# A change to a kernel

A Trainium2 kernel in Tile. Each change is traced through the code before it is run; then its result is given, and at the end why.

## The inputs

From the reference program:

~~~python
D_MODEL = 1024
BATCH = 1
SEQ = 512
DEPTH = 2
N_MIXERS = 2
SSM_GROUP = 16
SSM_GROUPS = D_MODEL // SSM_GROUP
SSM_STATE = 64
CONV_WIDTH = 3
FFN_HIDDEN = ((8 * D_MODEL + 3 * 256 - 1) // (3 * 256)) * 256
N_SSM_LAYERS = (DEPTH + 1) // 2
N_CONV_LAYERS = DEPTH // 2
RMS_EPS = 1e-6
DT_MIN = 1e-3
DT_MAX = 1e-1
kernel_name = "hybrid_s5_shortconv_adaln"
_drawn_inputs = setup_inputs
def setup_inputs(seed: int = 0) -> dict:
    key = jax.random.key(seed)
    ks = jax.random.split(key, 24)
    D, G, P, H, F = D_MODEL, SSM_GROUPS, SSM_STATE, SSM_GROUP, FFN_HIDDEN
    nrm = jax.random.normal
    x = nrm(ks[0], (BATCH, SEQ, D), jnp.float32)
    c = nrm(ks[1], (BATCH, D), jnp.float32)
    norm1_g = 1.0 + 0.02 * nrm(ks[2], (DEPTH, D), jnp.float32)
    norm2_g = 1.0 + 0.02 * nrm(ks[3], (DEPTH, D), jnp.float32)
    w_ada = 0.5 * D ** -0.5 * nrm(ks[4], (DEPTH, D, 6 * D), jnp.float32)
    b_ada = 0.01 * nrm(ks[5], (DEPTH, 6 * D), jnp.float32)
    n_idx = jnp.arange(P, dtype=jnp.float32)
    ssm_a_re = -0.5 + 0.01 * nrm(ks[6], (N_SSM_LAYERS, G, P), jnp.float32)
    ssm_a_im = math.pi * n_idx + 0.01 * nrm(ks[7], (N_SSM_LAYERS, G, P), jnp.float32)
    ssm_log_step = jax.random.uniform(ks[8], (N_SSM_LAYERS, G), jnp.float32,
                                      math.log(DT_MIN), math.log(DT_MAX))
    ssm_b_re = (2 * H) ** -0.5 * nrm(ks[9], (N_SSM_LAYERS, G, P, H), jnp.float32)
    ssm_b_im = (2 * H) ** -0.5 * nrm(ks[10], (N_SSM_LAYERS, G, P, H), jnp.float32)
    ssm_c_re = (2 * P) ** -0.5 * nrm(ks[11], (N_SSM_LAYERS, G, H, P), jnp.float32)
    ssm_c_im = (2 * P) ** -0.5 * nrm(ks[12], (N_SSM_LAYERS, G, H, P), jnp.float32)
    ssm_d = nrm(ks[13], (N_SSM_LAYERS, D), jnp.float32)
    ssm_w_out = D ** -0.5 * nrm(ks[14], (N_SSM_LAYERS, D, 2 * D), jnp.float32)
    conv_w_in = D ** -0.5 * nrm(ks[15], (N_CONV_LAYERS, D, 3 * D), jnp.float32)
    conv_w = CONV_WIDTH ** -0.5 * nrm(ks[16], (N_CONV_LAYERS, CONV_WIDTH, D), jnp.float32)
    conv_w_out = D ** -0.5 * nrm(ks[17], (N_CONV_LAYERS, D, D), jnp.float32)
    w_ffn_in = D ** -0.5 * nrm(ks[18], (DEPTH, D, 2 * F), jnp.float32)
    w_ffn_out = F ** -0.5 * nrm(ks[19], (DEPTH, F, D), jnp.float32)
    final_g = 1.0 + 0.02 * nrm(ks[20], (D,), jnp.float32)
    return {"x": x, "c": c, "norm1_g": norm1_g, "norm2_g": norm2_g,
            "w_ada": w_ada, "b_ada": b_ada,
            "ssm_a_re": ssm_a_re, "ssm_a_im": ssm_a_im, "ssm_log_step": ssm_log_step,
            "ssm_b_re": ssm_b_re, "ssm_b_im": ssm_b_im,
            "ssm_c_re": ssm_c_re, "ssm_c_im": ssm_c_im,
            "ssm_d": ssm_d, "ssm_w_out": ssm_w_out,
            "conv_w_in": conv_w_in, "conv_w": conv_w, "conv_w_out": conv_w_out,
            "w_ffn_in": w_ffn_in, "w_ffn_out": w_ffn_out, "final_g": final_g}
def setup_inputs(seed=0):
    import zlib
    import numpy as np
    out = dict(_drawn_inputs(seed))
    spreads = {}
    factors = {'norm1_g': 4.748,
     'norm2_g': 6.627,
     'b_ada': 3.072,
     'ssm_a_re': 64.0,
     'ssm_a_im': 51.432,
     'ssm_log_step': 58.864,
     'ssm_b_re': 64.0,
     'ssm_b_im': 64.0,
     'ssm_c_re': 64.0,
     'ssm_c_im': 64.0,
     'final_g': 8.783}
    for name, (base, spread) in spreads.items():
        noise = np.random.default_rng([zlib.crc32(name.encode()), seed]).standard_normal(out[name].shape)
        drawn = base * np.exp(spread * noise) if base else spread * noise
        out[name] = __import__('jax').numpy.asarray(drawn.astype(out[name].dtype))
    for name, factor in factors.items():
        out[name] = (out[name] * factor).astype(out[name].dtype)
    return out
~~~

## The kernel

This version passes the check below. Parts that the changes do not touch are left out, as marked.

~~~python
import math
from contextlib import ExitStack
import concourse.bass as bass
import concourse.tile as tile
from concourse import mybir
from concourse._compat import with_exitstack
F32 = mybir.dt.float32
F32R = mybir.dt.float32r
I32 = mybir.dt.int32
AF = mybir.ActivationFunctionType
ALU = mybir.AluOpType
AX = mybir.AxisListType
PSUM = bass.MemoryType.PSUM
P = 128
D = 1024
T = 512
TH = T // 2
KD = D // P
F = 2816
FP = F // 256
CH = 8
NC = T // CH
EPS = 1e-6
# ... lines 24 to 31 left out
def f32(ap):
    return ap.bitcast(F32)
class Env:
    pass
def common(tc, ctx):
# ... lines 37 to 39 left out
    e.V, e.A, e.G, e.PE, e.SP = nc.vector, nc.scalar, nc.gpsimd, nc.tensor, nc.sync
    e.cst = ctx.enter_context(tc.tile_pool(name="cst", bufs=1))
# ... lines 42 to 44 left out
    def ps(name):
        return e.pp.tile([P, 512], F32, tag="p", name=name)
    def big(name, dt=F32, pool=None):
        return (pool or e.bp).tile([P, 4096], dt, tag="big", name=name)
    def slot(shape, name, dt=F32):
        e.nslot += 1
        return e.wp.tile(shape, dt, tag=("hi", "lo")[e.nslot % 2], name=name)
    def raw(shape, name):
        return e.wp.tile(shape, F32, tag="raw", bufs=Weights.RAW, name=name)
    e.nslot, e.raw = 0, raw
    def tt(out, a, b, op, eng=None):
        (eng or e.V).tensor_tensor(out=out, in0=a, in1=b, op=op)
    e.ps, e.big, e.slot, e.tt = ps, big, slot, tt
    e.mul = lambda o, a, b, eng=None: tt(o, a, b, ALU.mult, eng)
    e.add = lambda o, a, b, eng=None: tt(o, a, b, ALU.add, eng)
    e.sub = lambda o, a, b, eng=None: tt(o, a, b, ALU.subtract, eng)
    e.stt = lambda o, a, s, b, op0, op1: e.V.scalar_tensor_tensor(out=o, in0=a, scalar=s, in1=b, op0=op0, op1=op1)
    e.ts = lambda o, a, s1, s2, op0, op1: e.V.tensor_scalar(out=o, in0=a, scalar1=s1, scalar2=s2, op0=op0, op1=op1)
    e.mm = lambda o, l, r, start, stop: e.PE.matmul(out=o, lhsT=l, rhs=r, start=start, stop=stop)
    e.tr = lambda o, i, idn: e.PE.transpose(out=o, in_=i, identity=idn)
    e.cp = lambda o, i: e.A.activation(out=o, in_=i, func=AF.Copy)
    e.vcp = lambda o, i: e.V.tensor_copy(out=o, in_=i)
    e.ident = e.cst.tile([P, P], F32, name="ident")
    e.ones1 = e.cst.tile([P, 2], F32, name="ones1")
    e.xT = e.cst.tile([P, KD, T], F32, name="xT")
    e.cvec = e.cst.tile([P, KD], F32, name="cvec")
    e.vec1 = e.cst.tile([P, 128], F32, name="vec1")
    e.vec2 = e.cst.tile([P, 40], F32, name="vec2")
# ... lines 73 to 78 left out
        self.e, self.src, self.raw, self.t, self.nd, self.np, self.pos = e, [], {}, {}, 0, 0, 0
    def add(self, w, n0, k0, k1):
        self.src.append(w[k0 * P:k1 * P, n0:n0 + 256])
# ... lines 82 to 84 left out
            t = self.e.wp.tile([P, ap.shape[0] // P, 256], F32, tag="raw", bufs=self.RAW, name=f"wr{self.nd}")
# ... lines 86 to 106 left out
class Ada:
# ... lines 108 to 111 left out
    def step(self, n=1):
        e = self.e
        self.finish()
        for _ in range(n):
            if not self.todo:
                return
            i, m, k = self.todo.pop(0)
            if k == 0:
                self.buf = e.big(f"ada{i}{m}").rearrange("p (s n) -> p s n", s=4)
            acc, r = self.buf[:, 0], self.buf[:, 1 + k % 3]
            e.SP.dma_start(out=r, in_=e.w_ada[i, k * P:(k + 1) * P, m * D:(m + 1) * D])
            if k == 0:
                e.V.tensor_scalar_mul(out=acc, in0=r, scalar1=e.cvec[:, 0:1])
            else:
                e.stt(acc, r, e.cvec[:, k:k + 1], acc, ALU.mult, ALU.add)
            if k == KD - 1:
                self.fin.append((i, m, acc))
                return
# ... lines 130 to 141 left out
def weave(*chains):
    for i in range(max(map(len, chains))):
        for c in chains:
            if i < len(c):
                c[i]()
def rsqrt_ops(e, n, src, scale):
    v, y, t = e.nst[:, 0, 0:n], e.nst[:, 1, 0:n], e.nst[:, 2, 0:n]
    ops = [lambda: e.ts(v, src, scale, EPS, ALU.mult, ALU.add),
# ... lines 150 to 155 left out
def rsqrt_small(e, n, src, scale):
    y, ops = rsqrt_ops(e, n, src, scale)
# ... lines 158 to 160 left out
def hybrid_trunk(ctx: ExitStack, tc, x, c, norm1_g, norm2_g, w_ada, b_ada,
# ... lines 162 to 166 left out
    V, A, PE, SP = e.V, e.A, e.PE, e.SP
# ... lines 168 to 176 left out
    mods, xT = e.mods, e.xT
# ... lines 178 to 219 left out
    def group(units, nk, rhs, s, tiles=None, kouter=False, hook=None, first=True, last=True):
# ... lines 221 to 223 left out
        ks = [(u, kk) for u in range(len(units[0])) for kk in range(units[0][u][0].shape[1])]
# ... lines 225 to 244 left out
    with tc.manual_schedule():
# ... lines 246 to 250 left out
        yT, tiles = ssm.run(group, getu, first)
# ... lines 252 to 265 left out
        class Norm:
# ... lines 267 to 278 left out
            def apply(self, ks):
                sl = SL[self.s]
                for k in ks:
                    t = ft("nt")[:, 0:TH]
                    e.stt(t, xT[:, k, sl], self.gs[:, k:k + 1], self.r[:, 0:TH], ALU.mult, ALU.mult)
                    A.activation(out=self.hi[:, k, sl], in_=t, func=AF.Identity, bias=self.sh[:, k:k + 1])
                    e.stt(self.lo[:, k, sl], t, self.sh[:, k:k + 1], f32(self.hi[:, k, sl]), ALU.add, ALU.subtract)
        def transition(tail, fix, gs, sh, first):
            hi = e.big("hhi", F32R).rearrange("p (k t) -> p k t", k=KD)
            lo = e.big("hlo", F32R).rearrange("p (k t) -> p k t", k=KD)
# ... lines 289 to 315 left out
        class Ffn:
            def __init__(self, i):
                self.i, self.hid, self.units = i, {}, None
            def evac(self, f, tiles, s):
                g0, g1, u0, u1 = tiles
                if f not in self.hid:
                    if f % 2 == 0:
                        self.cur = e.big(f"hid{f}", F32R).rearrange("p (f z q t) -> p f z q t", f=2, z=2, q=2)
                    self.hid[f] = self.cur[:, f % 2]
                th, tl = self.hid[f][:, 0], self.hid[f][:, 1]
                for q, (g, u) in enumerate(((g0, u0), (g1, u1))):
                    w = ft("sg")[:, 0:width(s)]
                    A.activation(out=w, in_=g[:, 0:width(s)], func=AF.Silu)
                    e.mul(w, w, u[:, 0:width(s)])
                    e.cp(th[:, q, SL[s]], w)
                    e.sub(tl[:, q, SL[s]], w, f32(th[:, q, SL[s]]))
# ... lines 332 to 350 left out
            def body(self, rhs, steps):
                for f in range(1, FP):
                    tiles = group(getu(2, 2, True), 2, rhs, 0, kouter=True)
                    self.evac(f, tiles, 0)
                    ada.step(steps)
# ... lines 356 to 367 left out
        def glu(k, pv, pg, s):
            g = ft("sg")[:, 0:width(s)]
            A.activation(out=g, in_=pg[:, 0:width(s)], func=AF.Sigmoid)
            e.mul(g, g, pv[:, 0:width(s)])
            e.stt(xT[:, k, SL[s]], g, mods[(0, 2)][:, k:k + 1], xT[:, k, SL[s]], ALU.mult, ALU.add)
            square(k, s)
        for o in range(PAIRS - 1):
# ... lines 375 to 380 left out
            ada.step(8)
# ... lines 382 to 394 left out
        W = lambda t, k: e.vec1[:, VCW + 8 * t + k:VCW + 8 * t + k + 1]
# ... lines 396 to 400 left out
        def conv_cv(k, pc, pv, s):
            if s < 2:
                cvt[k] = fp.tile([P, 10, NC], F32, tag="cv", bufs=2, name="cv")
# ... lines 404 to 407 left out
            e.cp(g, pc[:, 0:width(s)])
            e.mul(cv[:, j0:j1, :], g.rearrange("p (j c) -> p j c", c=NC),
                  pv[:, 0:width(s)].rearrange("p (j c) -> p j c", c=NC))
        def conv_rest(k, pb):
            cv = cvt.pop(k)
            V.tensor_copy(out=cv[:, 0:2, 1:NC], in_=cv[:, 8:10, 0:NC - 1])
            z = ft("nt")
            z3 = z.rearrange("p (j c) -> p j c", c=NC)
            A.activation(out=z3, in_=cv[:, 2:10, :], func=AF.Copy, scale=W(2, k))
            e.stt(z3, cv[:, 1:9, :], W(1, k), z3, ALU.mult, ALU.add)
            e.stt(z3, cv[:, 0:8, :], W(0, k), z3, ALU.mult, ALU.add)
            e.mul(z, z, pb)
            zt = zs[k // 4]
            e.cp(zt[:, 0, k % 4, :], z)
            e.sub(zt[:, 1, k % 4, :], z, f32(zt[:, 0, k % 4, :]))
        def conv_first(s, rhs, hook):
            if s == 1:
                zs[0] = e.big("z0", F32R).rearrange("p (z k t) -> p z k t", z=2, k=4)
# ... lines 426 to 430 left out
        for o in range(PAIRS):
            if o:
                if o == 2:
                    zs[1] = e.big("z1", F32R).rearrange("p (z k t) -> p z k t", z=2, k=4)
# ... lines 435 to 440 left out
            ada.step(4)
# ... lines 442 to 445 left out
        for o in range(2):
# ... lines 447 to 449 left out
            ada.step(4)
        while ada.todo:
            ada.step(8)
# ... lines 453 to 460 left out
        ov = out[0].rearrange("(c j) d -> j c d", j=CH)
        xg = {s: e.big(f"xg{s}").rearrange("p (k t) -> p k t", k=KD) for s in (1, 2)}
# ... lines 463 to 465 left out
        def fin_scale(k, s):
            A.activation(out=xg[s][:, k, 0:TH], in_=xT[:, k, SL[s]], func=AF.Copy, scale=e.vec2[:, 24 + k:25 + k])
        def fin_out(n, s):
            for b in range(2):
                yo = e.slot([P, D], "yo")
                for h in range(2):
                    ps = e.ps("yt")
                    for q in range(4):
                        e.tr(ps[:, q * P:(q + 1) * P], xg[s][:, 4 * h + q, b * P:(b + 1) * P], e.ident)
                    if h == 0:
                        A.activation(out=yo[:, 0:512], in_=ps, func=AF.Copy, scale=n.y[:, b:b + 1])
# ... lines 477 to 479 left out
                for jj in range(2):
                    (SP if jj == 0 else A).dma_start(out=ov[j0 + jj], in_=yo[jj * NC:(jj + 1) * NC, :])
# ... lines 482 to 491 left out
                n1.sums()
            fin_fix(j, t2, 2)
            if j == 2:
                fin_out(n1, 1)
        f1.tail(2, hook, t2)
        n2.sums()
        fin_out(n2, 2)
class Ssm:
    def __init__(self, e):
        self.e = e
    def run(self, group, getu, first):
        e = self.e
        with e.tc.tile_pool(name="sp", bufs=1) as sp:
            self.sp = sp
            self.loads()
# ... lines 507 to 550 stand in the diff
        V, A, G, SP = e.V, e.A, e.G, e.SP
        self.nat = sp.tile([64, 2, 64], F32, name="nat")
        self.ls = sp.tile([64, 1], F32, name="ls")
        self.crow = sp.tile([8, P], F32, name="crow")
        r128 = lambda ap: ap.rearrange("(k p) -> k p", p=P)
        SP.dma_start(out=self.nat[:, 0], in_=a["a_re"])
# ... lines 557 to 563 stand in the diff
                SP.dma_start(out=bnat[hf * 16:hf * 16 + 16, r],
                             in_=a["b"][r][hf * 32:hf * 32 + 32].rearrange("(t g) p h -> g t p h", t=2))
        xtok = e.big("xtok", pool=sp).rearrange("p (f j d) -> p f j d", f=2, j=CH)
        self.xtok = xtok
        xs = a["x"][0].rearrange("(c j) d -> c j d", j=CH)
        for hf in range(2):
            for t in range(2):
                b = hf * 2 + t
                SP.dma_start(out=xtok[t * 64:t * 64 + 64, hf], in_=xs[:, :, b * 256:b * 256 + 256])
        self.dn = sp.tile([64, P], F32, name="dn")
        V.memset(self.dn, 0.0)
        G.memset(e.ident, 0.0)
        G.affine_select(out=e.ident, in_=e.ident, compare_op=ALU.not_equal, fill=1.0, base=0, pattern=[[-1, P]],
                        channel_multiplier=1)
        V.memset(e.ones1, 1.0)
        A.dma_start(out=self.dn[:, 112:128], in_=a["d"].rearrange("(g h) -> g h", h=16))
        self.vr1 = sp.tile([P, P], F32, name="vr1")
        self.vr2 = sp.tile([32, P], F32, name="vr2")
        G.dma_start(out=self.vr2[0:16, :], in_=r128(a["b_ada"][0, 0:2 * D]))
        G.dma_start(out=self.vr2[16:24, :], in_=r128(a["norm1_g"][0]))
        G.dma_start(out=self.vr2[24:32, :], in_=r128(a["final_g"]))
        G.dma_start(out=self.vr1[0:32, :], in_=r128(a["b_ada"][0, 2 * D:]))
        G.dma_start(out=self.vr1[32:80, :], in_=r128(a["b_ada"][1]))
        G.dma_start(out=self.vr1[80:88, :], in_=r128(a["norm1_g"][1]))
        G.dma_start(out=self.vr1[88:104, :], in_=a["norm2_g"].rearrange("i (k p) -> (i k) p", p=P))
        G.dma_start(out=self.vr1[104:128, :], in_=a["conv_w"][0].rearrange("w (k p) -> (w k) p", p=P))
# ... lines 590 to 593 left out
        self.cnat = e.slot([P, 1024], "cnat").rearrange("p (r b q) -> p r b q", r=2, b=8)
        for r in range(2):
            SP.dma_start(out=self.cnat[:, r], in_=a["c_"][r].rearrange("(b e) h p -> (e h) b p", e=8))
    def aload(self, i):
        e = self.e
        while self.an <= min(i, len(self.au) - 1):
            m, hf, kp = self.au[self.an]
            t = e.slot([P, 2, 512], f"aw{self.an}")
# ... lines 602 to 605 left out
    def consts(self):
        e, sp, V = self.e, self.sp, self.e.V
        idn = e.ident
# ... lines 609 to 614 left out
        red = lambda o, i: V.tensor_reduce(out=o, in_=i, axis=AX.X, op=ALU.add)
        red(self.selg, idn.rearrange("p (c b z) -> p c b z", c=2, b=2)[:, :, :, 0])
        red(self.mask8, idn.rearrange("p (g h) -> p g h", h=16))
        red(self.s16, idn.rearrange("p (g h) -> p h g", h=16))
        red(self.s64, idn.rearrange("p (t c) -> p c t", t=2))
        e.vcp(self.selh, self.s16.unsqueeze(1).to_broadcast([P, 8, 16]))
        e.vcp(self.selc, self.s64.unsqueeze(1).to_broadcast([P, 2, 64]))
    def params(self):
        e, sp, V = self.e, self.sp, self.e.V
        mul, add, sub, stt, ts = e.mul, e.add, e.sub, e.stt, e.ts
        ps = e.ps("aps")
        idg = e.ident[0:64, 0:64].rearrange("p (f t g) -> p t f g", f=2, t=2)
        for q in (2, 0, 1):
            for t in range(2):
                lhs = self.ls.to_broadcast([64, 64]) if q == 2 else self.nat[:, q]
                e.mm(ps[t * 64:t * 64 + 64, q * 32:q * 32 + 32], lhs, idg[:, t], True, True)
        pc = e.ps("cps")
        e.tr(pc[:, 0:8], self.crow, e.ident[0:8, 0:8])
        e.A.activation(out=e.cvec, in_=pc[:, 0:8], func=AF.Silu)
# ... lines 634 to 637 left out
        def expf(out, src, X1, X2, X3, it):
            co = [1.0 / math.factorial(k) for k in range(8)]
            ops = [
                lambda: ts(X1, src, -88.0, 88.0, ALU.max, ALU.min),
# ... lines 642 to 645 left out
                lambda: V.tensor_scalar_mul(out=X1, in0=X2, scalar1=co[7]),
                lambda: ts(it, X3, 127.0, 8388608.0, ALU.add, ALU.mult)]
            for k in range(6, 0, -1):
                ops.append(lambda k=k: stt(X1, X1, co[k], X2, ALU.add, ALU.mult))
            ops.append(lambda: stt(out, X1, 1.0, it.bitcast(F32), ALU.add, ALU.mult))
            return ops
        weave(expf(DT, ps[:, 64:96], X1, X2, X3, it[:, 0]),
              [lambda: V.tensor_scalar_min(out=LR, in0=ps[:, 0:32], scalar1=-1e-4),
               lambda: e.vcp(LI, ps[:, 32:64]),
               lambda: mul(DEN, LR, LR),
               lambda: mul(T2, LI, LI),
# ... lines 657 to 662 left out
        mul(TH_, LI, DT)
        mul(MG, LR, DT)
        ang = [lambda: ts(N1, TH_, INV2PI, MAGIC, ALU.mult, ALU.add),
# ... lines 666 to 670 left out
               lambda: mul(ZZ, RR, RR)]
# ... lines 672 to 674 left out
        for k in range(6, 0, -1):
            if k < 6:
                sn.append(lambda k=k: stt(SN, SN, sc_[k], ZZ, ALU.add, ALU.mult))
            cs.append(lambda k=k: stt(CS, CS, cc_[k], ZZ, ALU.add, ALU.mult))
        sn.append(lambda: stt(SN, SN, 1.0, RR, ALU.add, ALU.mult))
        ex = expf(MG, MG, Y1, Y2, Y3, it[:, 1])
        weave(ang, ex[:n])
        weave(sn, cs, ex[n:])
        pw = self.pw = sp.tile([P, 2, 8, 32], F32, name="pw")
        AR, AI = pw[:, 0, 7, :], pw[:, 1, 7, :]
        weave([lambda: stt(T4, CS, 1.0, SN, ALU.add, ALU.mult), lambda: stt(AI, T4, 2.0, MG, ALU.mult, ALU.mult)],
              [lambda: mul(T1, SN, SN), lambda: ts(T1, T1, -2.0, 1.0, ALU.mult, ALU.add), lambda: mul(AR, T1, MG)])
        self.ptmp = sp.tile([P, 2, 4, 32], F32, name="ptmp")
        def cm(n, k):
            d, s = slice(8 - k - n, 8 - k), slice(8 - n, 8)
            br = pw[:, 0, 8 - k:9 - k, :].to_broadcast([P, n, 32])
            bi = pw[:, 1, 8 - k:9 - k, :].to_broadcast([P, n, 32])
            t0, t1 = self.ptmp[:, 0, 0:n, :], self.ptmp[:, 1, 0:n, :]
            return [lambda: mul(t0, pw[:, 1, s, :], bi),
                    lambda: mul(t1, pw[:, 1, s, :], br),
                    lambda: mul(pw[:, 0, d, :], pw[:, 0, s, :], br),
                    lambda: mul(pw[:, 1, d, :], pw[:, 0, s, :], bi),
                    lambda: sub(pw[:, 0, d, :], pw[:, 0, d, :], t0),
                    lambda: add(pw[:, 1, d, :], pw[:, 1, d, :], t1)]
        qs = [lambda: V.tensor_scalar_sub(out=T1, in0=AR, scalar1=1.0),
              lambda: mul(T3, AI, LI),
              lambda: mul(T5, AI, LR),
              lambda: mul(T2, T1, LR),
              lambda: mul(T6, T1, LI),
              lambda: add(T2, T2, T3),
              lambda: sub(T5, T5, T6),
              lambda: mul(QR, T2, DEN),
              lambda: mul(QI, T5, DEN)]
# ... lines 708 to 713 stand in the diff
        idn = e.ident
        bps = [e.ps("bps0"), e.ps("bps1")]
        bn = self.bnat.rearrange("p r t q h -> p r (t q) h")
        for r in range(2):
            for h in range(16):
                e.tr(bps[r][:, h * 32:h * 32 + 32], bn[0:32, r, :, h], idn[0:32, 0:32])
        bt = [b.rearrange("p (h g) -> p g h", g=32) for b in bps]
        bbs = [e.ps("bb0"), e.ps("bb1")]
        self.bb = [b.rearrange("p (g h) -> p g h", h=16) for b in bbs]
        self.bs = e.raw([P, 2, 32, 16], "bs")
        tmp = sp.tile([P, 1024], F32, tag="w3t", bufs=1, name="bbt").rearrange("p (r g h) -> p r g h", r=2, h=16)
        qr, qi = (q.unsqueeze(2).to_broadcast([P, 32, 16]) for q in self.q)
        mul(tmp[:, 0], qi, bt[1])
        mul(self.bs[:, 0], qr, bt[0])
        mul(tmp[:, 1], qi, bt[0])
# ... lines 729 to 739 stand in the diff
                e.cp(self.v[hf][:, r, :, 7, :], self.bs[:, r, hf * 16:hf * 16 + 16, :])
    def c_in(self):
        e, sp, idn = self.e, self.sp, self.e.ident
        cps = [e.ps("ctp0"), e.ps("ctp1")]
        for r in range(2):
            for f in range(2):
                for b in range(2):
# ... lines 747 to 778 stand in the diff
            e.cp(cl[:, 1, 0], h(pi))
            e.cp(cl[:, 1, 1], h(pr))
            if lv < 3:
                nr, ni = self.scr[:, 2 * lv, :], self.scr[:, 2 * lv + 1, :]
                e.mul(T1, pr, pr)
                e.mul(T2, pi, pi)
                e.stt(ni, pr, 2.0, pi, ALU.mult, ALU.mult)
                e.sub(nr, T1, T2)
                pr, pi = nr, ni
    def squares(self):
        e, sp, A = self.e, self.sp, self.e.A
        self.ssq = sp.tile([P, 2, CH], F32, name="ssq")
        junk = sp.tile([P, 256], F32, name="junk")
        for hf in range(2):
            for j in range(CH):
                A.activation(out=junk, in_=self.xtok[:, hf, j, :], func=AF.Square, accum_out=self.ssq[:, hf, j:j + 1])
    def stats(self):
        e = self.e
        s8 = self.sp.tile([P, CH], F32, name="s8")
        ps = e.ps("sps")
        self.rst, ops = rsqrt_ops(e, CH, ps[:, 0:CH], 1.0 / D)
        def sums():
# ... lines 801 to 815 stand in the diff
            up = [e.ps("up0"), e.ps("up1")]
            for g in range(8):
                for t in range(2):
                    q = slice(t * 64, t * 64 + 64)
                    e.tr(up[t][:, g * 64:g * 64 + 64], self.hrow[q, hf, b * 8 + g].rearrange("p j h -> p (j h)"),
                         e.ident[q, q])
            for t in range(2):
                g0 = t * 16 + b * 8
                e.cp(self.u[:, hf, g0:g0 + 8].rearrange("p g c -> p (g c)"), up[t])
    def x_t(self):
        e = self.e
        for hf in range(2):
            for q in range(2):
                for jq in range(2):
                    ps = e.ps("xtp")
                    for j in range(4):
                        e.tr(ps[:, j * P:j * P + P], self.xtok[:, hf, jq * 4 + j, q * P:q * P + P], e.ident)
                    dst = e.xT[:, hf * 4 + q:hf * 4 + q + 3:2, jq * 256:jq * 256 + 256]
                    e.cp(dst.rearrange("p t (j c) -> p t j c", c=NC), ps.rearrange("p (j t c) -> p t j c", j=4, t=2))
    def gemv_mm(self, s, n0, n1):
        e = self.e
        if n0 == 0:
            self.gps[s] = e.ps(f"gmv{s}")
        ps = self.gps[s]
        for n in range(n0, n1):
            z, kp = n // 4, n % 4
            w = self.aw.pop(s * 8 + n)
            for ch in range(2):
                for kk in range(2):
                    q = (2 * ch + kk) * 32
                    k = 2 * kp + kk
                    e.mm(ps[q:q + 32, z * 256:z * 256 + 256], e.cvec[:, k:k + 1].to_broadcast([P, 32]),
                         w[:, kk, ch * 256:ch * 256 + 256], kp == 0, kp == 3)
            self.aload(s * 8 + n + 8)
    def gemv_cols(self, s):
        e = self.e
        ge = self.sp.tile([P, 512], F32, tag="ge", bufs=1, name="ge")
        e.cp(ge, self.gps[s])
        ps = e.ps("gcol")
        for z in range(2):
            for o in range(4):
                c0 = z * 256 + (o % 2) * P
                e.mm(ps[:, z * 4 + o:z * 4 + o + 1], ge[:, c0:c0 + P], self.selg[:, o // 2:o // 2 + 1], True, True)
        return ps
    def gemv_fin(self, hf):
        e = self.e
        ps = self.gemv_cols(hf)
        gm = self.sp.tile([P, 2, 4], F32, tag="gm", bufs=2, name="gm")
        e.add(gm[:, 0], ps[:, 0:4], e.vec2[:, 8 + hf * 4:12 + hf * 4])
        e.add(gm[:, 1], ps[:, 4:8], e.vec2[:, hf * 4:hf * 4 + 4])
        e.stt(gm[:, 0], gm[:, 0], 1.0, e.vec2[:, 16 + hf * 4:20 + hf * 4], ALU.add, ALU.mult)
        gx = self.sp.tile([P, 8, 8], F32, tag="gx", bufs=2, name="gx")
        e.mul(gx, gm.rearrange("p v k -> p (v k)").unsqueeze(2).to_broadcast([P, 8, 8]),
              self.mask8.unsqueeze(1).to_broadcast([P, 8, 8]))
        ps = e.ps("gup")
        e.mm(ps[:, 0:64], self.selh.rearrange("p j h -> p (j h)"), gx.rearrange("p a b -> p (a b)"), True, True)
        e.vcp(self.gu[:, hf].rearrange("p v g -> p (v g)"), ps[:, 0:64])
    def gemv_gate(self):
        e = self.e
        ps = self.gemv_cols(2)
        e.add(e.mods[(0, 2)], ps[:, 0:KD], e.vec1[:, 0:KD])
    def umod(self, hf):
        e, u, gu = self.e, self.u, self.gu
        for g in range(32):
            s, o = gu[:, hf, 0, g:g + 1], gu[:, hf, 1, g:g + 1]
            if g % 2 == 0:
                e.A.activation(out=u[:, hf, g, :], in_=u[:, hf, g, :], func=AF.Identity, scale=s, bias=o)
            else:
                e.ts(u[:, hf, g, :], u[:, hf, g, :], s, o, ALU.mult, ALU.add)
    def v_ops(self, hf, r, E, now=False):
        e = self.e
        sh = [P, 4, 7, 16]
        ops = []
        def block(g0):
            gs = slice(hf * 16 + g0, hf * 16 + g0 + 4)
            pr, pi = (self.pw[:, z, 1:8, gs].rearrange("p j g -> p g j").unsqueeze(3).to_broadcast(sh) for z in range(2))
            bb = (self.bs[:, 0], self.bs[:, 1]) if E else self.bb
            m0, m1 = (bb[z][:, gs, :].unsqueeze(2).to_broadcast(sh) for z in (r, 1 - r))
            d = self.v[hf][:, r, g0:g0 + 4, 0:7, :]
            st = {}
            def first():
                q = self.sp.tile([P, 1024], F32, tag="w3t", bufs=1, name="vq") if E else e.ps("vq")
                st["q"] = q[:, 0:448].rearrange("p (g j h) -> p g j h", g=4, j=7)
                e.mul(st["q"], pi, m1, E)
            return [first, lambda: e.mul(d, pr, m0, E), lambda: (e.sub if r == 0 else e.add)(d, d, st["q"], E)]
        for g0 in range(0, 16, 4):
            ops += block(g0)
        if now:
            weave(ops)
        return ops
    def build_w3(self, hf):
        e = self.e
        t = e.big(f"w3{hf}").rearrange("p (r g j h) -> p r g j h", r=2, g=16, j=8)
        self.w3[hf] = t
        sh = [P, 8, 8, 16]
        for r in range(2):
            for g0 in range(0, 16, 8):
                gs = slice(hf * 16 + g0, hf * 16 + g0 + 8)
                pr, pi = (self.pw[:, z, :, gs].rearrange("p j g -> p g j").unsqueeze(3).to_broadcast(sh) for z in range(2))
                m0, m1 = (self.ct[:, z, gs, :].unsqueeze(2).to_broadcast(sh) for z in (r, 1 - r))
                q = self.sp.tile([P, 1024], F32, tag="w3t", bufs=1, name="w3t").rearrange("p (g j h) -> p g j h", g=8, j=8)
                d = t[:, r, g0:g0 + 8]
# ... lines 918 to 939 stand in the diff
                gp = b * 4 + i
                for r in range(2):
                    for tq in range(2):
                        o = (r * 4 + i) * 64
# ... lines 944 to 953 stand in the diff
                for r in range(2):
# ... lines 955 to 977 stand in the diff
        for b in range(4):
            ps = e.ps("yps")
            self.yp[hf].append(ps)
# ... lines 981 to 1048 stand in the diff
_OUTS = [((1, 512, 1024), "float32")]
def kernel(**inputs):
    import numpy as _np
    import concourse.bacc as _bacc
    import concourse.tile as _tile
    from concourse import mybir as _mybir
    from concourse.bass_utils import run_bass_kernel_spmd as _run
    nc = _bacc.Bacc("TRN2", target_bir_lowering=False, num_devices=1)
    arrays, args = {}, []
    for name in _INS:
        a = _np.ascontiguousarray(inputs[name])
        arrays[f"in_{name}_dram"] = a
        args.append(nc.dram_tensor(f"in_{name}_dram", a.shape, _mybir.dt.from_np(a.dtype), kind="ExternalInput").ap())
    for i, (shape, dtype) in enumerate(_OUTS):
        dt = _mybir.dt.from_np(_np.dtype(dtype))
        args.append(nc.dram_tensor(f"out_{i}_dram", shape, dt, kind="ExternalOutput").ap())
# ... lines 1065 to 1069 left out
~~~

## The check

Each version is built for the chip and then run in the instruction-level simulator with its race detector on. The run must end, and the outputs must be finite and agree with the reference within bounds. A version can fail by a data race, a semaphore race, a deadlock, NaN or inf, wrong values, a read of memory that it has not written, or a refusal by the build. The simulator fills memory that was never written with NaN and refuses most reads of bytes that still belong to an earlier tile. Tile gives a tile its slot at its first write; tiles of one tag take their slots in the order in which the code first writes them, while other ready work may be reordered; a deadlock over slots is found when the kernel is built. The race detector takes semaphore waits and drains, with what follows from them, as order. Queue order serves between TensorE's matmuls and transposes, except in the row-tile case below; on another engine it does not order a compute instruction's write after an earlier compute instruction's read, whatever the distance. It also counts as data races, when nothing orders them, two engines on one PSUM bank and 32-partition quadrant, reads included; two matmuls from different row tiles of one tiling mode into one bank and quadrant; and two Pool instructions in which different Q7 cores both read or both write the same 16 partitions, the cores being counted from each operand's start partition. A wait on an engine's compute instruction covers its earlier compute instructions. Most reads of SBUF or PSUM bytes last written under another tensor's name are refused, padding included.

## Change 1, to the kernel above

~~~diff
--- before.py
+++ after.py
@@ -507,44 +507,63 @@
             self.consts()
             self.params()
             self.squares()
+            self.vectors()
             self.b_in()
-            weave(self.stats(), self.v_ops(0, 0, None))
+            rs = self.stats()
+            weave(rs, self.cm(4, 4), self.v_ops(0, 0, None))
             self.v_ops(0, 1, e.G, True)
-            self.hrows()
-            self.gemv_mm(0, 0, 4)
+            self.gemv_mm(0, 0, 8)
+            self.hrows(0)
+            self.rows_t(0)
             self.c_in()
-            self.gemv_mm(0, 4, 8)
-            self.rows_t(0)
-            self.rows_t(1)
+            v1 = self.v_ops(1, 0, None)
+            weave(v1[0:6])
             self.gemv_fin(0)
-            self.v_ops(1, 0, None, True)
+            self.build_w1(0, 0)
             self.umod(0)
-            self.build_w1(0)
-            self.v_ops(1, 1, None, True)
+            self.build_w1(0, 1)
+            self.c_blocks()
+            self.krev_mm(0)
+            weave(v1[6:12])
             self.build_w3(0)
             self.build_s(0)
+            self.hrows(1)
+            self.rows_t(1)
+            self.v_ops(1, 1, None, True)
             self.transitions()
             self.gemv_mm(1, 0, 8)
+            self.krev_fin(0)
             self.gemv_fin(1)
             self.umod(1)
-            self.x_t()
-            self.krev(0)
-            self.build_w1(1)
-            self.scan(0)
+            self.build_w1(1, 0)
+            self.build_w1(1, 1)
+            self.krev_mm(1)
             self.build_s(1)
-            self.krev(1)
             self.build_w3(1)
             self.gemv_mm(2, 0, 8)
             self.gemv_gate()
+            self.scan(0, 0)
             self.y_intra(0)
+            self.krev_fin(1)
             e.ws.dma(2)
             e.ws.prep(1)
-            self.y_inter(0)
+            self.scan(0, 1)
+            self.y_inter(0, 0)
+            self.scan(0, 2)
+            self.y_inter(0, 1)
+            self.x_t()
+            self.y_tr(0, 0)
+            self.y_tr(0, 1)
             self.y_intra(1)
-            self.scan(1)
+            self.scan(1, 0)
             e.ws.prep(3)
             st = first(0)
-            self.y_inter(1)
+            self.scan(1, 1)
+            self.y_inter(1, 0)
+            self.scan(1, 2)
+            self.y_inter(1, 1)
+            self.y_tr(1, 0)
+            self.y_tr(1, 1)
         return self.yT, st
     def loads(self):
         e, sp, a = self.e, self.sp, self.e.args
@@ -557,7 +576,7 @@
         SP.dma_start(out=self.nat[:, 1], in_=a["a_im"])
         A.dma_start(out=self.ls, in_=a["ls"].unsqueeze(1))
         A.dma_start(out=self.crow, in_=r128(a["c"][0]))
-        bnat = e.big("bnat").rearrange("p (r t q h) -> p r t q h", r=2, t=2, h=16)
+        bnat = e.xT.rearrange("p k t -> p (k t)").rearrange("p (r t q h) -> p r t q h", r=2, t=2, h=16)
         self.bnat = bnat
         for r in range(2):
             for hf in range(2):
@@ -708,6 +727,24 @@
         weave(qs, cm(1, 1) + cm(2, 2))
         self.q = (QR, QI)
         self.scr, self.cm = scr, cm
+    def vectors(self):
+        e, sp, idn = self.e, self.sp, self.e.ident
+        ps = e.ps("dps")
+        e.tr(ps[:, 0:64], self.dn, idn[0:64, 0:64])
+        e.tr(ps[:, 64:96], self.vr2, idn[0:32, 0:32])
+        e.tr(ps[:, 128:256], self.vr1, idn)
+        dcol = sp.tile([P, 64], F32, name="dcol")
+        e.cp(dcol, ps[:, 0:64])
+        e.cp(e.vec2[:, 0:32], ps[:, 64:96])
+        e.cp(e.vec1, ps[:, 128:256])
+        self.ctb = [e.raw([P, 32, 2, 16], f"ctb{r}") for r in range(2)]
+        for r in range(2):
+            e.G.memset(self.ctb[r], 0.0)
+        self.w2 = e.big("w2").rearrange("p (j g h) -> p j g h", j=CH, h=16)
+        e.G.memset(self.w2, 0.0)
+        self.dk = e.slot([P, 64, 16], "dk")
+        e.mul(self.dk, dcol.unsqueeze(2).to_broadcast([P, 64, 16]),
+              e.ident[:, 112:128].unsqueeze(1).to_broadcast([P, 64, 16]), e.G)
     def b_in(self):
         e, sp, V = self.e, self.sp, self.e.V
         mul, add, sub = e.mul, e.add, e.sub
@@ -729,11 +766,9 @@
         sub(self.bs[:, 0], self.bs[:, 0], tmp[:, 0])
         mul(self.bs[:, 1], qr, bt[1])
         add(self.bs[:, 1], self.bs[:, 1], tmp[:, 1])
-        for op in self.cm(4, 4):
-            op()
         for r in range(2):
             e.cp(self.bb[r], self.bs[:, r])
-        self.v, self.w1, self.w2, self.w3, self.yp, self.yT, self.gps = {}, {}, {}, {}, {}, {}, {}
+        self.v, self.w1, self.w3, self.yp, self.yT, self.gps = {}, {}, {}, {}, {}, {}
         for hf in range(2):
             self.v[hf] = e.big(f"v{hf}").rearrange("p (r g j h) -> p r g j h", r=2, g=16, j=8)
             for r in range(2):
@@ -747,32 +782,22 @@
                     for t in range(2):
                         e.mm(cps[r][t * 64:t * 64 + 64, (f * 2 + b) * P:(f * 2 + b) * P + P],
                              self.cnat[:, r, f * 4 + t * 2 + b], idn, True, True)
-        ct = e.slot([P, 1024], "ct").rearrange("p (r g h) -> p r g h", r=2, h=16)
-        self.ct = ct
-        self.ctb = [e.raw([P, 32, 2, 16], f"ctb{r}") for r in range(2)]
+        self.ct = e.slot([P, 1024], "ct").rearrange("p (r g h) -> p r g h", r=2, h=16)
         for r in range(2):
-            s = 1.0 if r == 0 else -1.0
-            e.G.memset(self.ctb[r], 0.0)
-            src = cps[r].rearrange("p (g h) -> p g h", h=16)
-            e.A.activation(out=ct[:, r], in_=src, func=AF.Copy, scale=s)
+            e.A.activation(out=self.ct[:, r], in_=cps[r].rearrange("p (g h) -> p g h", h=16), func=AF.Copy,
+                           scale=1.0 if r == 0 else -1.0)
+    def c_blocks(self):
+        for r in range(2):
             for t in range(2):
                 q = slice(t * 64, t * 64 + 64)
-                e.A.activation(out=self.ctb[r][q, :, t, :], in_=src[q], func=AF.Copy, scale=s)
-        ps = e.ps("dps")
-        e.tr(ps[:, 0:64], self.dn, idn[0:64, 0:64])
-        e.tr(ps[:, 64:96], self.vr2, idn[0:32, 0:32])
-        e.tr(ps[:, 128:256], self.vr1, idn)
-        self.dcol = sp.tile([P, 64], F32, name="dcol")
-        e.cp(self.dcol, ps[:, 0:64])
-        e.cp(e.vec2[:, 0:32], ps[:, 64:96])
-        e.cp(e.vec1, ps[:, 128:256])
+                self.e.vcp(self.ctb[r][q, :, t, :], self.ct[q, r])
     def transitions(self):
         e, sp, V = self.e, self.sp, self.e.V
-        self.co = sp.tile([P, 4, 2, 2, 2, 16], F32, name="co")
+        self.co = sp.tile([P, 4, 4, 2, 2, 8], F32, name="co")
         pr, pi = self.pw[:, 0, 0, :], self.pw[:, 1, 0, :]
         T1, T2 = self.scr[:, 24, :], self.scr[:, 25, :]
         for lv in range(4):
-            h = lambda z: z.rearrange("p (f g) -> p f g", f=2)
+            h = lambda z: z.rearrange("p (f g) -> p f g", f=4)
             cl = self.co[:, lv].rearrange("p f r s g -> p r s f g")
             e.cp(cl[:, 0, 0], h(pr))
             e.A.activation(out=cl[:, 0, 1], in_=h(pi), func=AF.Copy, scale=-1.0)
@@ -801,15 +826,15 @@
             e.add(s8, self.ssq[:, 0], self.ssq[:, 1])
             e.mm(ps[:, 0:CH], self.selc.rearrange("p t c -> p (t c)"), s8, True, True)
         return [sums] + ops
-    def hrows(self):
+    def hrows(self, hf):
         e, A = self.e, self.e.A
-        self.hrow = e.big("hrow").rearrange("p (f g j h) -> p f g j h", f=2, g=16, j=CH)
-        for hf in range(2):
-            for j in range(CH):
-                A.activation(out=self.hrow[:, hf, :, j, :], in_=self.xtok[:, hf, j, :].rearrange("p (g h) -> p g h", h=16),
-                             func=AF.Copy, scale=self.rst[:, j:j + 1])
-        self.u = e.big("u").rearrange("p (f g c) -> p f g c", f=2, c=NC)
-        self.gu = self.sp.tile([P, 2, 2, 32], F32, name="gu")
+        if hf == 0:
+            self.hrow = e.big("hrow").rearrange("p (f g j h) -> p f g j h", f=2, g=16, j=CH)
+            self.u = e.big("u").rearrange("p (f g c) -> p f g c", f=2, c=NC)
+            self.gu = self.sp.tile([P, 2, 2, 32], F32, name="gu")
+        for j in range(CH):
+            A.activation(out=self.hrow[:, hf, :, j, :], in_=self.xtok[:, hf, j, :].rearrange("p (g h) -> p g h", h=16),
+                         func=AF.Copy, scale=self.rst[:, j:j + 1])
     def rows_t(self, hf):
         e = self.e
         for b in range(2):
@@ -918,22 +943,21 @@
                 e.mul(q, pi, m1, e.G)
                 e.mul(d, pr, m0, e.G)
                 (e.add if r == 0 else e.sub)(d, d, q, e.G)
-    def build_w1(self, hf):
-        e = self.e
-        t = e.big(f"w1{hf}", pool=self.sp if hf else None).rearrange("p (r g q) -> p r g q", g=16, r=2)
-        self.w1[hf] = t
-        for r in (0, 1):
-            for g in range(0, 16, 4):
-                ps = e.ps("w1p")
-                for b in range(4):
-                    e.tr(ps[:, b * P:b * P + P], self.v[hf][:, r, g + b].rearrange("p j h -> p (j h)"), e.ident)
-                e.cp(t[:, r, g:g + 4].rearrange("p g q -> p (g q)"), ps)
+    def build_w1(self, hf, r):
+        e = self.e
+        if r == 0:
+            t = e.xT.rearrange("p k t -> p (k t)") if hf == 0 else e.big("w11")
+            self.w1[hf] = t.rearrange("p (r g q) -> p r g q", g=16, r=2)
+        for g in range(0, 16, 4):
+            ps = e.ps("w1p")
+            for b in range(4):
+                e.tr(ps[:, b * P:b * P + P], self.v[hf][:, r, g + b].rearrange("p j h -> p (j h)"), e.ident)
+            e.cp(self.w1[hf][:, r, g:g + 4].rearrange("p g q -> p (g q)"), ps)
     def build_s(self, hf):
         e = self.e
         if hf == 0:
-            self.sx = e.big("sx").rearrange("p (f c r g) -> p f c r g", f=2, c=NC, r=2)
+            self.sx = e.big("sx").rearrange("p (f c r g) -> p f c r g", f=4, c=NC, r=2)
             e.V.memset(self.sx[:, :, 0], 0.0)
-        t = self.sx[:, hf]
         for b in range(4):
             ps = e.ps("sps")
             for i in range(4):
@@ -944,10 +968,10 @@
                         e.mm(ps[tq * 64:tq * 64 + 64, o:o + 64], self.w1[hf][:, r, gp, tq * 64:tq * 64 + 64],
                              self.u[:, hf, tq * 16 + gp, :], True, True)
             src = ps.rearrange("p (r i c) -> p c r i", r=2, i=4)
-            e.cp(t[:, 1:, :, b * 4:b * 4 + 4], src[:, 0:NC - 1])
-    def krev(self, hf):
-        e = self.e
-        pk = e.ps("krp")
+            e.cp(self.sx[:, hf * 2 + b // 2, 1:, :, b % 2 * 4:b % 2 * 4 + 4], src[:, 0:NC - 1])
+    def krev_mm(self, hf):
+        e = self.e
+        pk = self.pk = e.ps("krp")
         for b in range(4):
             for i in range(4):
                 gp = b * 4 + i
@@ -955,23 +979,20 @@
                     e.mm(pk[i * 32:i * 32 + 32, b * P:b * P + P],
                          self.ctb[r][:, hf * 16 + gp].rearrange("p t h -> p (t h)"),
                          self.v[hf][:, r, gp].rearrange("p j h -> p (j h)"), r == 0, r == 1)
+    def krev_fin(self, hf):
+        e = self.e
         ks = self.sp.tile([P, 512], F32, tag="ks", bufs=1, name="ks")
-        e.cp(ks, pk)
+        e.cp(ks, self.pk)
+        pt = e.ps("krt")
+        e.mm(pt, e.ident, self.dk[:, hf * 32:hf * 32 + 32].rearrange("p (t b z) h -> p b t z h", t=2, b=4), True, False)
+        for b in range(4):
+            e.mm(pt[:, b * P:b * P + P], ks[:, b * P:b * P + P], e.ident, False, b == 3)
         kr = self.sp.tile([P, 2, 4, 4, 16], F32, tag="kr", bufs=1, name="kr")
-        e.mul(kr.rearrange("p t b i h -> p (t b i) h"),
-              self.dcol[:, hf * 32:hf * 32 + 32].unsqueeze(2).to_broadcast([P, 32, 16]),
-              e.ident[:, 112:128].unsqueeze(1).to_broadcast([P, 32, 16]), e.G)
-        pt = e.ps("krt")
-        for b in range(4):
-            e.tr(pt[:, b * P:b * P + P], ks[:, b * P:b * P + P], e.ident)
-        e.add(kr, kr, pt.rearrange("p (b i t h) -> p t b i h", b=4, i=4, t=2))
+        e.cp(kr.rearrange("p t b i h -> p t b (i h)"), pt.rearrange("p (b i t h) -> p t b i h", b=4, i=4, t=2))
         krf = kr.rearrange("p t b i h -> p (t b i) h")
-        w = e.big(f"w2{hf}").rearrange("p (j g h) -> p j g h", j=CH, h=16)
-        self.w2[hf] = w
-        e.G.memset(w, 0.0)
         for j in range(CH):
             n = 16 * (j + 1)
-            e.A.dma_start(out=w[0:n, CH - 1 - j], in_=krf[P - n:P])
+            e.A.dma_start(out=self.w2[0:n, CH - 1 - j], in_=krf[P - n:P])
     def y_intra(self, hf):
         e = self.e
         self.yp[hf] = []
@@ -981,68 +1002,76 @@
             for i in range(4):
                 for t in range(2):
                     g = t * 16 + b * 4 + i
-                    e.mm(ps[t * 64:t * 64 + 64, i * P:i * P + P], self.u[:, hf, g, :], self.w2[hf][:, :, g, :],
+                    e.mm(ps[t * 64:t * 64 + 64, i * P:i * P + P], self.u[:, hf, g, :], self.w2[:, :, g, :],
                          i == 0, False)
-    def scan(self, hf):
-        e = self.e
-        X = self.sx[:, hf]
-        if hf == 0:
-            cf = e.ps("scc")[:, 0:256].rearrange("p (l r x) -> p l r x", l=4, r=2)
-            e.vcp(cf, self.co[:, :, hf].rearrange("p l r s g -> p l r (s g)"))
+    def scan(self, hf, part):
+        e = self.e
+        if part == 0:
+            if hf == 0:
+                self.cf = e.ps("scc")[:, 0:256].rearrange("p (l f r x) -> p l f r x", l=4, f=2, r=2)
+                e.vcp(self.cf, self.co[:, :, 0:2].rearrange("p l f r s g -> p l f r (s g)"))
+                self.scq = [e.ps("scq0"), e.ps("scq1")]
+            else:
+                self.cf = self.co[:, :, 2:4].rearrange("p l f r s g -> p l f r (s g)")
+                self.scq = [self.sp.tile([P, 512], F32, tag=t, bufs=1, name="scq") for t in ("ge", "ks")]
+            self.nq = 0
+        def step(f, src, dst, n, lv):
+            ops = []
+            for a in range(0, n, 16):
+                b = min(n, a + 16)
+                m = b - a
+                q = self.scq[self.nq % 2][:, 0:32 * m].rearrange("p (n r x) -> p n r x", n=m, r=2)
+                self.nq += 1
+                q2 = q.rearrange("p n r (s g) -> p n r s g", s=2)
+                ops += [lambda q=q, a=a, b=b, m=m: e.mul(
+                    q, src[:, a:b].rearrange("p n r g -> p n (r g)").unsqueeze(2).to_broadcast([P, m, 2, 16]),
+                    self.cf[:, lv, f].unsqueeze(1).to_broadcast([P, m, 2, 16]))]
+                ops += [lambda q2=q2, a=a, b=b, s=s: e.add(dst[:, a:b], dst[:, a:b], q2[:, :, :, s, :]) for s in range(2)]
+            return ops
+        def X(f):
+            return self.sx[:, hf * 2 + f]
+        if part == 0:
+            for lv in range(3):
+                s = 1 << lv
+                n = (NC - 1) // (2 * s)
+                weave(*[step(f, X(f)[:, s:2 * s * n:2 * s], X(f)[:, 2 * s:2 * s * n + 1:2 * s], n, lv) for f in range(2)])
+            for i in range(8, NC - 8, 8):
+                weave(*[step(f, X(f)[:, i:i + 1], X(f)[:, i + 8:i + 9], 1, 3) for f in range(2)])
         else:
-            cf = self.co[:, :, hf].rearrange("p l r s g -> p l r (s g)")
-        def step(src, dst, n, lv):
-            for a in range(0, n, 8):
-                b = min(n, a + 8)
-                m = b - a
-                if hf == 0:
-                    q = e.ps("scq")[:, 0:64 * m]
-                else:
-                    q = e.slot([P, 512], "scq")[:, 0:64 * m]
-                q = q.rearrange("p (n r x) -> p n r x", n=m, r=2)
-                e.mul(q, src[:, a:b].rearrange("p n r g -> p n (r g)").unsqueeze(2).to_broadcast([P, m, 2, 32]),
-                      cf[:, lv].unsqueeze(1).to_broadcast([P, m, 2, 32]))
-                q2 = q.rearrange("p n r (s g) -> p n r s g", s=2)
-                for s in range(2):
-                    e.add(dst[:, a:b], dst[:, a:b], q2[:, :, :, s, :])
-        for lv in range(3):
-            s = 1 << lv
-            n = (NC - 1) // (2 * s)
-            step(X[:, s:2 * s * n:2 * s], X[:, 2 * s:2 * s * n + 1:2 * s], n, lv)
-        for i in range(8, NC - 8, 8):
-            step(X[:, i:i + 1], X[:, i + 8:i + 9], 1, 3)
-        for lv in (2, 1, 0):
-            s = 1 << lv
-            n = NC // (2 * s) - 1
-            step(X[:, 2 * s:2 * s * n + 1:2 * s], X[:, 3 * s:2 * s * n + s + 1:2 * s], n, lv)
-    def y_inter(self, hf):
-        e = self.e
-        y2 = e.big(f"yT{hf}", F32R).rearrange("p (z k t) -> p z k t", z=2, k=4)
-        self.yT[hf] = y2
-        yts = []
-        for b in range(4):
+            f = part - 1
+            for lv in (2, 1, 0):
+                s = 1 << lv
+                n = NC // (2 * s) - 1
+                weave(step(f, X(f)[:, 2 * s:2 * s * n + 1:2 * s], X(f)[:, 3 * s:2 * s * n + s + 1:2 * s], n, lv))
+    def y_inter(self, hf, z):
+        e = self.e
+        if z == 0:
+            self.yT[hf] = e.big(f"yT{hf}", F32R).rearrange("p (z k t) -> p z k t", z=2, k=4)
+            self.yts = []
+        for b in (2 * z, 2 * z + 1):
             ps = self.yp[hf][b]
             for i in range(4):
                 gp = b * 4 + i
                 for r in range(2):
                     for t in range(2):
                         q = slice(t * 64, t * 64 + 64)
-                        e.mm(ps[q, i * P:i * P + P], self.sx[q, hf, :, r, gp],
+                        e.mm(ps[q, i * P:i * P + P], self.sx[q, hf * 2 + z, :, r, gp % 8],
                              self.w3[hf][q, r, gp].rearrange("p j h -> p (j h)"), False, i == 3 and r == 1)
             if b % 2 == 0:
-                yts.append(e.slot([P, CH, 8, 16], "yt"))
-            e.A.activation(out=yts[-1][:, :, b % 2 * 4:b % 2 * 4 + 4, :].rearrange("p j g h -> p g j h"),
+                self.yts.append(e.slot([P, CH, 8, 16], "yt"))
+            e.A.activation(out=self.yts[-1][:, :, b % 2 * 4:b % 2 * 4 + 4, :].rearrange("p j g h -> p g j h"),
                            in_=ps.rearrange("p (g j h) -> p g j h", g=4, j=CH), func=AF.Gelu_apprx_tanh)
-        for b in range(2):
-            for jq in range(2):
-                ps = e.ps("ytp")
-                for j in range(4):
-                    e.tr(ps[:, j * P:j * P + P], yts[b][:, CH - 1 - jq * 4 - j].rearrange("p g h -> p (g h)"), e.ident)
-                pv = ps.rearrange("p (j t c) -> p t j c", j=4, t=2)
-                dst = [y2[:, z, b:b + 3:2, jq * 256:jq * 256 + 256].rearrange("p t (j c) -> p t j c", c=NC)
-                       for z in range(2)]
-                e.cp(dst[0], pv)
-                e.sub(dst[1], pv, f32(dst[0]))
+    def y_tr(self, hf, z):
+        e = self.e
+        for jq in range(2):
+            ps = e.ps("ytp")
+            for j in range(4):
+                e.tr(ps[:, j * P:j * P + P], self.yts[z][:, CH - 1 - jq * 4 - j].rearrange("p g h -> p (g h)"), e.ident)
+            pv = ps.rearrange("p (j t c) -> p t j c", j=4, t=2)
+            dst = [self.yT[hf][:, w, z:z + 3:2, jq * 256:jq * 256 + 256].rearrange("p t (j c) -> p t j c", c=NC)
+                   for w in range(2)]
+            e.cp(dst[0], pv)
+            e.sub(dst[1], pv, f32(dst[0]))
 _INS = ["x", "c", "norm1_g", "norm2_g", "w_ada", "b_ada", "ssm_a_re", "ssm_a_im", "ssm_log_step",
         "ssm_b_re", "ssm_b_im", "ssm_c_re", "ssm_c_im", "ssm_d", "ssm_w_out", "conv_w_in", "conv_w",
         "conv_w_out", "w_ffn_in", "w_ffn_out", "final_g"]
~~~

### Trace

1. Hunks in order.
   - `run`: new call order; `weave(rs, self.cm(4, 4), self.v_ops(0, 0, None))`; gemv 0 whole; hrows, build_w1, krev, scan, y_inter split.
   - `loads`: `bnat` becomes a view of `e.xT`.
   - `vectors`: `dps` bank, `dcol`, `vec1`, `vec2`, `ctb` (tag raw), one shared `w2` (tag big), `dk` (slot).
   - `b_in`: its loop over `self.cm(4, 4)` is removed, and `w2` leaves the dict line.
   - `c_in` and `c_blocks`: `ctb` is filled by VectorE from `ct`.
   - `transitions`: `co` has four quarters.
   - `hrows(hf)`; `build_w1(hf, r)` into `xT` or big `w11`; `build_s` with quarter-indexed `sx`.
   - `krev_mm` and `krev_fin`: D enters through a matmul of `dk`; `kr` is a copy.
   - `scan(hf, part)`: products in `scq0`, `scq1` or tags `ge`, `ks`.
   - `y_inter(hf, z)`, `y_tr(hf, z)`.

2. `bnat` and `w1[0]` on `xT`. The bnat DMAs write partitions 0 to 31, and `b_in` transposes `bn[0:32, ...]`. `build_w1(0, 0)` and `(0, 1)` overwrite it after `b_in`. `build_s(0)` reads r = 0 and 1 after both are built. `x_t` writes `xT` only after `scan(0, 2)`. Every view belongs to the one tile `e.xT`, so name and order both hold.

3. Big slots. The old peak: v0, v1, u, w30, sx, w20 are live together at `krev(0)`, six tiles. The new sequence is w2, v0, v1, hrow, u; v0 ends at `krev_mm(0)`; w30 and sx make w2, v1, hrow, u, w30, sx, six. hrow ends at `rows_t(1)`, and w11 takes its place, six. At yT0's first write, in `y_tr(0, 0)`, w30 has ended with `y_inter(0, 1)`, and the live set is w2, u, sx, w31, yT0, five. The demand does not rise above what passed.

4. Raw and hi/lo tags. `ctb0`, `ctb1` now precede `bs`, so three raw buffers are live together; `Weights.RAW` is left out, so this stays open. `dk` is a long-lived slot. An `aw` load that finds its tag full waits for a later gemv matmul whose own weights are already loaded, and that matmul does not need the waiting load, so no cycle is formed by it. The wp size is left out.

5. PSUM at its fullest: krp for half 1, scc, scq0, scq1 and four yps are eight tiles. `e.cp(ks, self.pk)` ends krp before `krt` is written. The Trainium skill's PSUM page gives eight banks. The sum fits.

6. Does the removed `cm(4, 4)` still precede its readers? `cm(n, k)` has `d, s = slice(8 - k - n, 8 - k), slice(8 - n, 8)`.
   - cm(1, 1) writes index 6.
   - cm(2, 2) writes 4 and 5.
   - cm(4, 4) writes 0 to 3, from 4 to 7.
   - Index 7 is AR, AI.

   After `params`, `pw[:, :, 0:4, :]` has therefore been written by nothing. The old `b_in` ran cm(4, 4) to its end before `v_ops`. Now it runs only inside the weave.

7. The weave by hand, with `c[i]()` for each chain in turn.
   - i = 0: `sums`; cm op 0, `mul(t0, pw[:, 1, s, :], bi)`, which writes only ptmp; v op 0, `first()`, which does `e.mul(st["q"], pi, m1, E)`. There `pi` is `self.pw[:, 1, 1:8, gs]`, which includes indices 1, 2 and 3 of the imaginary part.
   - i = 1: cm op 1 writes t1; v op 1 is `e.mul(d, pr, m0, E)` and reads the real part at 1 to 3, also unwritten.
   - i = 2: cm first writes the real part of 0 to 3; v combines d and q.
   - i = 3: cm first writes the imaginary part. Block g0 = 4 does its `first()` here, reading the imaginary product before the add of t1.
   - i = 5: cm's last add.
   - i = 11: the last v op, of block g0 = 12, long after cm has ended.

   The scheduler cannot rescue v op 0. At i = 0 the read precedes the write in the code, so the recorded dependency is write after read, which holds cm's write behind it. `pw` is a fresh `sp.tile` with name `pw`, whose lines 1 to 3 no instruction has touched. VectorE thus reads never-written bytes on every schedule, and the NaN there would enter `v[0]` for r = 0, then `w1` and krev.

8. Could another writer of pw exist? The printed `params` ends with `weave(qs, cm(1, 1) + cm(2, 2))` and stores `self.scr, self.cm`. The lines left out in `params` lie before the `pw = self.pw = sp.tile(...)` line or in blocks the diff prints in full. No memset of `pw` stands between that tile and the weave. The finding stands.

9. `krev_fin` order of D. `ks` rows are (i t h), since `pk[i*32:i*32+32]` receives `"p t h -> p (t h)"`. `e.mm(pt[:, b*P...], ks[...], e.ident)` yields columns (b i t h), and `kr` reads them so. The `dk` operand is `"p (t b z) h -> p b t z h"`, columns (b t i h). For t = 0, i = 1 the value lands at column 16, which is read as i = 0, t = 1. The D terms go to wrong groups, a second fault, of values. The copy also has `kr` as [P, 2, 4, 64] against an input of [P, 2, 4, 4, 16]; the counts agree at 512, and whether the builder objects is not shown.

10. `w2` shared. The memset of zero is once; both halves write the same triangle `self.w2[0:n, CH - 1 - j]`; `y_intra(0)` stands before `krev_fin(1)` in the code, and `y_intra(1)` after it. Tile orders the DMA against the reads. No stale entry survives.

11. `scan`: m is at most 16, so `32 * m` is 512, the width of each scq. `co` as [l, f, r, s, 8] gives x = 16, equal to `(r g)` of one quarter. `y_inter` with `gp % 8` and `hf * 2 + z` matches the placement by `b // 2` and `b % 2 * 4` in `build_s`. These shapes agree.

12. `ctb`: Pool zeroes it in `vectors`, `c_blocks` writes its diagonal blocks, and `krev_mm(0)` follows. `vec1`, `vec2` are written before `gemv_fin`. These close by position.

13. Weighing. The unwritten read of `pw` indices 1 to 3 is certain on every schedule and comes early, in the first woven step. The misplaced D would come later and would show only as values. The shape of the `kr` copy and the raw-tag count are only possible faults. The forecast is a read of memory never written, with NaN as its consequence.

Verdict before the run: it reads memory that it has not written, or goes out of bounds (chance of passing: 3 in 100).

### Result

The version read memory that it had not written, or went out of bounds.

~~~text
RuntimeError: Attempt to read data for sbuf tensor pw_223 (id: 47) accessed memory that's partially uninitialized
~~~

## Trying a fix

Step 7 found it: `pw_223` is `pw`, whose indices 1 to 3 `first()` reads before the woven `cm(4, 4)` writes them. The v chain must follow cm. Weaving also slips in `scan`: at level 0 both chains overwrite `scq[0]` before the adds. Step 9's D order is mended too.

~~~diff
--- before.py
+++ after.py
@@ -511,5 +511,5 @@
             self.b_in()
             rs = self.stats()
-            weave(rs, self.cm(4, 4), self.v_ops(0, 0, None))
+            weave(rs, self.cm(4, 4) + self.v_ops(0, 0, None))
             self.v_ops(0, 1, e.G, True)
             self.gemv_mm(0, 0, 8)
@@ -985,9 +985,9 @@
         e.cp(ks, self.pk)
         pt = e.ps("krt")
-        e.mm(pt, e.ident, self.dk[:, hf * 32:hf * 32 + 32].rearrange("p (t b z) h -> p b t z h", t=2, b=4), True, False)
+        e.mm(pt, e.ident, self.dk[:, hf * 32:hf * 32 + 32].rearrange("p (t y) h -> p y t h", t=2), True, False)
         for b in range(4):
             e.mm(pt[:, b * P:b * P + P], ks[:, b * P:b * P + P], e.ident, False, b == 3)
         kr = self.sp.tile([P, 2, 4, 4, 16], F32, tag="kr", bufs=1, name="kr")
-        e.cp(kr.rearrange("p t b i h -> p t b (i h)"), pt.rearrange("p (b i t h) -> p t b i h", b=4, i=4, t=2))
+        e.cp(kr.rearrange("p t b i h -> p t (b i) h"), pt.rearrange("p (y t h) -> p t y h", y=16, t=2))
         krf = kr.rearrange("p t b i h -> p (t b i) h")
         for j in range(CH):
@@ -1021,5 +1021,5 @@
                 b = min(n, a + 16)
                 m = b - a
-                q = self.scq[self.nq % 2][:, 0:32 * m].rearrange("p (n r x) -> p n r x", n=m, r=2)
+                q = self.scq[(self.nq if part else f) % 2][:, 0:32 * m].rearrange("p (n r x) -> p n r x", n=m, r=2)
                 self.nq += 1
                 q2 = q.rearrange("p n r (s g) -> p n r s g", s=2)
~~~

All six cm operations now precede the first v operation, so `pw` is fully written. D enters in (b i t h) columns, and the copy of `kr` has equal shapes. In part 0 each scan chain keeps its own product buffer. The failing version was built before the read was refused, and no tile is added, so slots should still fit. A race or value fault that the early stop hid remains the main risk. Chance of passing: 82 in 100.

The patched version passed the check.

The run confirms that the first unwritten read is gone and that slots fit; it was not on a chip. The patch cures the fault and gives up only the interleaving of `cm(4, 4)` with the v chain. No hunk was tested alone. The scan hunk stays unproven: `ssm_log_step`, scaled by 58.864, is below -135 and is clipped to -88, so the states are too small for the bounds to test.

## Why change 1 failed

The rule is the check's, no read of unwritten bytes, together with the code's order: Tile orders a recorded dependency, and here it is the write that waits for the read. Before the change, `for op in self.cm(4, 4):` in `b_in` finished before any `v_ops`.

A chip would be harmed too: the code has it multiply by whatever lies in SBUF, real part included on trip 1. On trip 3 block `g0 = 4` would take an imaginary part still lacking `t1` (not run). With the drawn `ssm_log_step` the coefficients beside these factors are near zero, so finite leftovers in SBUF might not show in the output there.

The trace in hindsight. The forecast was right, and by the real cause: steps 6 and 7 decided it. Step 9's second fault is real by the code, though the failing version was not run that far. The patched version also rewrites the `kr` copy with equal shapes, so its pass leaves open what the old copy would have done, beyond that the failing version was built. Step 4's doubt about the raw tag is settled: the patched version keeps `ctb0` and `ctb1` before `bs` and ran to its end. Step 11 compared the shapes in `scan` but not the life of the products. At level 0, n = 31 gives two chunks for each quarter, and `step` picks buffers while the lists are built. Both chains thus start on `scq[0]`, and the second product replaces the first before its adds. No run shows this as wrong values.

To carry over. When a block of writes is moved from before its readers into an interleaving helper beside them, run the first trips by hand and check that every index the reader slices is already written, and that no chain overwrites a scratch buffer whose product another chain has still to read. The helper orders two chains only by position in their lists, not by what one needs from the other.
